# A change to a kernel

A Trainium2 kernel in Tile. Each change is traced through the code before it is run; then its result is given, and at the end why.

## The inputs

From the reference program:

~~~python
D_MODEL = 1024
BATCH = 1
SEQ = 2048
DEPTH = 1
GRID_W = 64
CTX_LEN = 256
D_MIX = D_MODEL
EPS = 1e-6
A_GROUPS = 4
A_WIDTH = D_MIX // 2
A_GROUP_DIM = A_WIDTH // A_GROUPS
CHUNK_A = 128
ROWS_PER_CHUNK = CHUNK_A // GRID_W
B_HEADS = 4
B_WIDTH = D_MIX - A_WIDTH
B_DV = B_WIDTH // B_HEADS
B_DK = B_DV // 2
B_KEY_WIDTH = B_HEADS * B_DK
GATE_RANK = 16
GATE_TAU = 16.0
CHUNK_B = 64
N_GROUPS = 8
EXPERTS_PER_GROUP = 8
N_EXPERTS = N_GROUPS * EXPERTS_PER_GROUP
TOP_K = 2
D_EXPERT = D_MODEL // 2
MOE_BLOCK = 128
OFF_AU = 0
OFF_AV = OFF_AU + A_WIDTH
OFF_BQ = OFF_AV + A_WIDTH
OFF_BR = OFF_BQ + B_KEY_WIDTH
OFF_BK = OFF_BR + B_WIDTH
OFF_BV = OFF_BK + B_KEY_WIDTH
OFF_BG = OFF_BV + B_WIDTH
D_IN = OFF_BG + 2 * GATE_RANK
kernel_name = 'hymba_gmlp_gla_hmoe_dit'
_drawn_inputs = setup_inputs
def setup_inputs(seed: int = 0) -> dict:
    key = jax.random.key(seed)
    ks = jax.random.split(key, 32)
    L, D = DEPTH, D_MODEL
    nrm = lambda k, shape, s: jax.random.normal(k, shape, jnp.float32) * s
    return {
        'x': nrm(ks[0], (BATCH, SEQ, D), 1.0),
        'c': nrm(ks[1], (BATCH, D), 1.0),
        'ctx': nrm(ks[2], (BATCH, CTX_LEN, D), 1.0),
        'c_ctx': nrm(ks[3], (D,), 1.0),
        'w_mod': nrm(ks[4], (L, D, 6 * D), 0.5 * D ** -0.5),
        'b_mod': nrm(ks[5], (L, 6 * D), 0.01),
        'g_norm1': 1.0 + nrm(ks[6], (L, D), 0.01),
        'w_in': nrm(ks[7], (L, D, D_IN), D ** -0.5),
        'ln_v_g': 1.0 + nrm(ks[8], (L, A_WIDTH), 0.01),
        'ln_v_b': nrm(ks[9], (L, A_WIDTH), 0.01),
        'w_sp': nrm(ks[10], (L, A_GROUPS, CHUNK_A, CHUNK_A), CHUNK_A ** -0.5),
        'b_sp': 1.0 + nrm(ks[11], (L, A_GROUPS, CHUNK_A), 0.01),
        'w_gate_up': nrm(ks[12], (L, 2, GATE_RANK, B_KEY_WIDTH), GATE_RANK ** -0.5),
        'b_gate': nrm(ks[13], (L, 2, B_KEY_WIDTH), 0.01),
        'g_gla': 1.0 + nrm(ks[14], (L, B_WIDTH), 0.01),
        'w_out': nrm(ks[15], (L, D_MIX, D), D_MIX ** -0.5),
        'g_norm2': 1.0 + nrm(ks[16], (L, D), 0.01),
        'w_router_g': nrm(ks[17], (L, D, N_GROUPS), D ** -0.5),
        'b_router_g': nrm(ks[18], (L, N_GROUPS), 0.01),
        'w_router_e': nrm(ks[19], (L, D, N_EXPERTS), D ** -0.5),
        'b_router_e': nrm(ks[20], (L, N_EXPERTS), 0.01),
        'w1': nrm(ks[21], (L, N_EXPERTS, D, D_EXPERT), D ** -0.5),
        'w3': nrm(ks[22], (L, N_EXPERTS, D, D_EXPERT), D ** -0.5),
        'w2': nrm(ks[23], (L, N_EXPERTS, D_EXPERT, D), D_EXPERT ** -0.5),
        'g_final': 1.0 + nrm(ks[24], (D,), 0.01),
    }
def setup_inputs(seed=0):
    import zlib
    import numpy as np
    out = dict(_drawn_inputs(seed))
    spreads = {}
    factors = {'ctx': 6.405,
     'c_ctx': 8.0,
     'b_mod': 4.192,
     'g_norm1': 8.0,
     'ln_v_g': 8.0,
     'ln_v_b': 8.0,
     'b_sp': 8.0,
     'b_gate': 8.0,
     'g_gla': 8.0,
     'g_norm2': 8.0,
     'b_router_g': 8.0,
     'b_router_e': 25.258,
     'g_final': 31.505}
    for name, (base, spread) in spreads.items():
        noise = np.random.default_rng([zlib.crc32(name.encode()), seed]).standard_normal(out[name].shape)
        drawn = base * np.exp(spread * noise) if base else spread * noise
        out[name] = __import__('jax').numpy.asarray(drawn.astype(out[name].dtype))
    for name, factor in factors.items():
        out[name] = (out[name] * factor).astype(out[name].dtype)
    return out
~~~

## The kernel

This version passes the check below. Parts that the changes do not touch are left out, as marked.

~~~python
from contextlib import ExitStack
import concourse.bass as bass
import concourse.tile as tile
from concourse import mybir
from concourse._compat import with_exitstack
F32 = mybir.dt.float32
F32R = mybir.dt.float32r
BF = mybir.dt.bfloat16
I32 = mybir.dt.int32
U32 = mybir.dt.uint32
AF = mybir.ActivationFunctionType
OP = mybir.AluOpType
AX = mybir.AxisListType
P = 128
S, D, LC = 2048, 1024, 256
KD = D // P
NT, NCT = S // P, LC // P
NP, NCP = NT // 2, NCT // 2
H, DK, DV, CB = 4, 64, 128, 64
G, NE, EG, F = 8, 64, 8, 512
KF = F // P
EPS = 1e-6
RS_C = 2.0 ** -65.56
@with_exitstack
def kernel_body(ctx: ExitStack, tc: tile.TileContext, a: dict, out: bass.AP):
    nc = tc.nc
    vec, act, pool, pe, sp = nc.vector, nc.scalar, nc.gpsimd, nc.tensor, nc.sync
    ctx.enter_context(tc.manual_schedule())
    const = ctx.enter_context(tc.tile_pool(name="const", bufs=1))
    dram = ctx.enter_context(tc.tile_pool(name="dram", bufs=1, space=bass.MemoryType.DRAM))
    ps1 = ExitStack()
    psp = ps1.enter_context(tc.tile_pool(name="ps", bufs=1, space=bass.MemoryType.PSUM))
    wa = ctx.enter_context(tc.tile_pool(name="wa", bufs=14))
    wb = ctx.enter_context(tc.tile_pool(name="wb", bufs=16))
    p1s = ExitStack()
    p1k = p1s.enter_context(tc.tile_pool(name="p1k", bufs=1))
    p1x = p1s.enter_context(tc.tile_pool(name="p1x", bufs=4))
    NB = {"tp": 2, "mm": 4, "aux": 2}
    def pt(tag, shape, name):
        return psp.tile(list(shape), F32, name=name, tag=tag, bufs=NB[tag])
    def dt(name, shape):
        return dram.tile(list(shape), F32, name=name)
# ... lines 43 to 49 left out
    bcD = dt("bcD", [4, D])
    tabD = dt("tabD", [NE * S, 2])
    def rsqrt(sm, dst, src, scale, n):
        x = sm.tile([P, n], F32, name="rs_x", tag=f"rs_x{n}", bufs=2)
        t = sm.tile([P, n], F32, name="rs_t", tag=f"rs_t{n}", bufs=2)
        vec.tensor_scalar(x, src, scale, EPS, op0=OP.mult, op1=OP.add)
        vec.tensor_scalar(t.bitcast(I32), x.bitcast(I32), 1, 0x7FFFFFFF,
                          op0=OP.logical_shift_right, op1=OP.bitwise_xor)
        vec.tensor_scalar(dst, t, RS_C, None, op0=OP.mult)
        for _ in range(3):
            vec.scalar_tensor_tensor(t, dst, -0.5, dst, op0=OP.mult, op1=OP.mult)
            vec.tensor_tensor(t, t, x, op=OP.mult)
            vec.scalar_tensor_tensor(dst, t, 1.5, dst, op0=OP.add, op1=OP.mult)
    def split_w(raw, hi, lo):
        act.activation(hi, raw, AF.Copy)
        vec.tensor_tensor(lo, raw, hi.bitcast(F32), op=OP.subtract)
    def mm3(o, lh, ll, wh, wl, start, stop):
        pe.matmul(o, lh, wh, start=start, stop=False)
        pe.matmul(o, lh, wl, start=False, stop=False)
        pe.matmul(o, ll, wh, start=False, stop=stop)
    def wraw(stg, src, n, per, cols, tag="x", bufs=2):
        out_ = []
        for k0 in range(0, n, per):
            m = min(per, n - k0)
            raw = stg.tile([P, m, cols], F32, name="raw", tag=tag, bufs=bufs)
            sp.dma_start(out=raw, in_=src[:, k0:k0 + m])
            out_.append(raw)
        return out_
    def wsplit1(raw, wp, hs, ls):
        m, cols = raw.shape[1], raw.shape[2]
        hi = wp.tile([P, m, cols], F32R, name="hi", tag="w")
        lo = wp.tile([P, m, cols], F32R, name="lo", tag="w")
        split_w(raw, hi, lo)
        hs += [hi[:, i] for i in range(m)]
        ls += [lo[:, i] for i in range(m)]
    def cload(name, shape, src=None, dt=F32, p=const):
        t = p.tile(list(shape), dt, name=name)
        sp.dma_start(out=t, in_=a[name] if src is None else src)
        return t
    es = ExitStack()
    wk = es.enter_context(tc.tile_pool(name="p1a", bufs=1))
    XT = {}
    def xload(pr):
        isc = pr < 0
        XT[pr] = []
        for t in range(2):
            x = wk.tile([P, D], F32, name="x", tag="x", bufs=2)
            r0 = (2 * (pr + NCP if isc else pr) + t) * P
            sp.dma_start(out=x, in_=(a["ctx"] if isc else a["x"])[r0:r0 + P])
            XT[pr].append(x)
    cs = cload("cs", [P, KD, 2])
    sig = const.tile([P, KD, 2], F32, name="sig")
    act.activation(sig, cs, AF.Silu)
    aT = const.tile([P, KD, 2], F32, name="aT")
    shT = const.tile([P, KD, 2], F32, name="shT")
    mrow = wa.tile([2, 2, 512], F32, name="mrow0", tag="w"), wa.tile([2, 2, 512], F32, name="mrow1", tag="w")
    bmod = wa.tile([2, D], F32, name="bmod0", tag="w"), wa.tile([2, D], F32, name="bmod1", tag="w")
    mtile = [wb.tile([P, D], F32, name="wt", tag="w") for _ in range(2 * KD)]
# ... lines 108 to 110 left out
        sp.dma_start(out=mtile[i], in_=a["w_modA"][i // KD, i % KD])
# ... lines 112 to 115 left out
    sp.dma_start(out=bmod[1], in_=a["b_mod"][:, D:2 * D].to_broadcast([2, D]))
    g1T = cload("g1T", [P, KD], p=p1k)
    cst = cload("cst", [P, 7 * P])
    ident, tri_f, tri_b, str_f, str_b, low, ones = (cst[:, i * P:(i + 1) * P] for i in range(7))
    raw_v = wraw(wb, a["w_v"], KD, 2, 512, "w", 16)
    trs = wk.tile([P, 4, P], F32R, name="trs")
# ... lines 122 to 124 left out
    wuw = wk.tile([98, H, 2, DK], F32, name="wuw", tag="la")
# ... lines 126 to 130 left out
        sp.dma_start(out=wuw[96:98, :, d, :],
                     in_=a["b_gate"][d:d + 1].rearrange("r (h k) -> r h k", h=H).to_broadcast([2, H, DK]))
    wuw = wuw.rearrange("r h d k -> r (h d k)")
    wup = wk.tile([98, 512], F32R, name="wup")
    wuh = wk.tile([98, 512], F32R, name="wuh", tag="lah")
    isb = wk.tile([98, 2], F32, name="isb")
# ... lines 137 to 140 left out
    dec = p1k.tile([P, 2 * (NT + NCT), H], F32, name="dec")
    qh, ql, rh, rl = [], [], [], []
    kgh, kgl, vh, vl, uh, ul, ah, al = ([] for _ in range(8))
    zgT = [wk.tile([98, P], F32R, name=f"zgT{i}") for i in range(2)]
    for z in zgT:
        vec.memset(z[96:98].bitcast(F32), 1.0)
    sf = [wk.tile([64, 512], F32, name=f"sf{i}") for i in range(2)]
    vec.memset(sf[0], 0.0)
    tt = wk.tile([P, 4, P], F32, name="tt")
    wsp = wk.tile([P, 4, P], F32, name="wsp")
    lng = wk.tile([P, 4], F32, name="lng")
    nsf = 0
    SSQ = {}
    def xsq(pr):
        ss = SSQ[pr] = wk.tile([P, 2], F32, name="ss", tag="ss")
        for t in range(2):
            sq = wk.tile([P, D], BF, name="sq", tag="ke")
            act.activation(sq, XT[pr][t], AF.Square, accum_out=ss[:, t:t + 1])
    def xnorm(pr):
        rs = wk.tile([P, 2], F32, name="rs", tag="rs")
        rsqrt(wk, rs, SSQ[pr], 1.0 / D, 2)
        for t in range(2):
            vec.tensor_scalar(XT[pr][t], XT[pr][t], rs[:, t:t + 1], None, op0=OP.mult)
    XH, XL = {}, {}
    def xhl_new(pr, g):
        for X, n in ((XH, "xh"), (XL, "xl")):
            if g == 0:
                X[pr] = []
            X[pr].append(p1x.tile([P, 2, 256], F32R, name=n, tag=n))
        return XH[pr][-1], XL[pr][-1]
    def xtr(pr, g):
# ... lines 172 to 178 left out
        xf = wk.tile([P, 2, 256], F32, name="xf", tag="xf", bufs=2)
# ... lines 180 to 187 left out
    LHL = {}
    KG, PV, KZ, VV, LA, PB, PR, KDt, KE = ({} for _ in range(9))
    def lhs(pr, t, k):
        ts = slice(t * P, (t + 1) * P)
        return XH[pr][k // 2][:, k % 2, ts], XL[pr][k // 2][:, k % 2, ts]
    def kv_mm(pr, t, k0, k1):
        ti = 2 * pr + t
# ... lines 195 to 201 left out
        if k1 == KD:
            kz = KZ[ti] = wk.tile([P, 352], F32, name="kz", tag="kz", bufs=2)
            act.activation(kz[:, 0:288], KG[ti], AF.Copy)
            zh = wk.tile([P, 32], F32R, name="zh", tag="zh")
# ... lines 206 to 208 left out
            VV[ti] = wk.tile([P, 512], F32, name="vv", tag="vv", bufs=2)
# ... lines 210 to 212 left out
    def zg_t(ti):
        pz = pt("tp", [96, P], "pz")
        pe.transpose(pz, KZ[ti][:, 256:352], ident)
        vec.tensor_copy(zgT[ti % 2][0:96], pz)
    def lg_mm(ti):
        lg = pt("aux", [P, 512], "lg")
        pe.matmul(lg, zgT[ti % 2], wup, start=True, stop=True)
        LA[ti] = wk.tile([P, 512], F32, name="la", tag="la")
        e1 = wk.tile([P, 512], F32, name="e1", tag="e1")
        act.activation(e1, lg, AF.Abs)
        act.activation(e1, e1, AF.Exp, scale=-1.0)
        act.activation(e1, e1, AF.Ln, bias=1.0)
        vec.scalar_tensor_tensor(LA[ti], lg, 0.0, e1, op0=OP.min, op1=OP.subtract)
        LHL[ti] = [wk.tile([P, 512], F32R, name=n, tag=n) for n in ("lah", "lal")]
        split_w(LA[ti], *LHL[ti])
    def pb_mm(ti):
# ... lines 229 to 232 left out
        def sums(ps, tri):
            for d in range(2):
                for i in range(2):
                    pe.matmul(ps[:, d], tri[d], lav[i][:, d], start=i == 0, stop=i == 1)
# ... lines 237 to 245 left out
        if not isc:
            en = wk.tile([P, 2, H, DK], F32, name="en", tag="e1")
            act.activation(en, pb, AF.Exp, scale=-1.0)
            KE[ti] = wk.tile([P, H, 2, DK], F32, name="ke", tag="ke")
            for d in range(2):
                vec.tensor_tensor(KE[ti][:, :, d], kk, en[:, d], op=OP.mult)
        er = wk.tile([P, 2, H, DK], F32, name="er", tag="er")
        act.activation(er, pr_, AF.Exp)
        KDt[ti] = wk.tile([P, H, 2, DK], F32, name="kd", tag="kd")
        for d in range(2):
            vec.tensor_tensor(KDt[ti][:, :, d], kk, er[:, d], op=OP.mult)
        if not isc:
            eb = wk.tile([P, 512], F32, name="eb", tag="lal")
# ... lines 259 to 261 left out
    def pk_tr(ti):
        pk = pt("tp", [P, 512], "pk")
        for h in range(H):
            pe.transpose(pk[:, h * P:(h + 1) * P], KE[ti][:, h].rearrange("p d k -> p (d k)"), ident)
        kt = wk.tile([P, 512], F32, name="kt", tag="er")
        vec.tensor_copy(kt, pk)
        pool.dma_start(out=kveD[ti, :, 0:512], in_=kt)
    def pkv_mm(ti):
        nonlocal nsf
        ci = 2 * (ti + NCT)
        for c in range(2):
# ... lines 273 to 282 left out
            kb = wk.tile([P, 512], F32, name="kb", tag="kb", bufs=2)
# ... lines 284 to 289 left out
    sc = [p1k.tile([P, 512], F32, name=f"sc{i}") for i in range(2)]
    pool.memset(sc[0][64:128], 0.0)
    nsb = 0
    def back(ci, tag="kbb"):
        nonlocal nsb
        s0, s1 = sc[nsb % len(sc)], sc[(nsb + 1) % len(sc)]
        nsb += 1
        kb = wk.tile([P, 512], F32, name="kbb", tag=tag, bufs=2)
        sp.dma_start(out=kb[64:128], in_=kvbD[ci])
        for h in range(H):
            hs = slice(h * P, (h + 1) * P)
            pool.tensor_scalar(s1[64:128, hs], s0[64:128, hs], dec[64:128, ci, h:h + 1], None, op0=OP.mult)
        pool.tensor_tensor(s1[64:128], s1[64:128], kb[64:128], op=OP.add)
    T = NT - 1
    PU, PAV, GU, GA = {}, {}, {}, {}
    def u_mm(pr, cp, i):
        if i == 0:
            PU[pr, cp] = pt("mm", [P, 2, 256], "pu")
        cs_ = slice((2 * cp + i) * P, (2 * cp + i + 1) * P)
        for k in range(KD):
            mm3(PU[pr, cp][:, i], uh[k][:, cs_], ul[k][:, cs_], XH[pr][k // 2][:, k % 2], XL[pr][k // 2][:, k % 2],
                k == 0, k == KD - 1)
    def u_gelu(pr, cp):
        GU[cp] = wk.tile([P, 2, 256], F32, name="gu", tag="gu", bufs=2)
        act.activation(GU[cp], PU[pr, cp], AF.Gelu_apprx_tanh)
    def av_mm(pr, t, k0, k1):
        if k0 == 0:
            PAV[t] = pt("mm", [P, 512], "pav")
        for k in range(k0, k1):
            lh, ll = lhs(pr, t, k)
            mm3(PAV[t], lh, ll, ah[k], al[k], k == 0, k == KD - 1)
    def av_ln(t):
        ga = GA[t] = wk.tile([P, 4, P], F32, name="ga", tag="ga", bufs=2)
        act.activation(ga, PAV[t], AF.Gelu_apprx_tanh)
        st = wk.tile([P, 4, 6], F32, name="st", tag="st")
        mv = wk.tile([P, 4, 2], F32, name="mv", tag="mv")
# ... lines 326 to 329 left out
        rs = wk.tile([P, 4], F32, name="rs4", tag="rs4")
# ... lines 331 to 333 left out
    def psx_mm(pr, t):
        ti, ga = 2 * pr + t, GA[t]
# ... lines 336 to 339 left out
        if ti < T:
            mf = wk.tile([P, 4, P], F32, name="mf", tag="mf")
        else:
            mf = wb.tile([P, 4, P], F32, name="mf", tag="w")
# ... lines 344 to 380 left out
    def ua_load(i):
        src, k = (a["w_u"], i) if i < KD else (a["w_av"], i - KD)
        raw = wk.tile([P, 512], F32, name="raw", tag="gu" if i % 4 < 2 else "ga", bufs=2)
        sp.dma_start(out=raw, in_=src[:, k])
        raw_ua.append(raw)
    def ua_split(i):
        hs, ls = (uh, ul) if i < 4 else (ah, al)
        hi = wb.tile([P, 2, 512], F32R, name="hi", tag="w")
        lo = wb.tile([P, 2, 512], F32R, name="lo", tag="w")
        for j in range(2):
            split_w(raw_ua[2 * i + j], hi[:, j], lo[:, j])
            hs.append(hi[:, j])
            ls.append(lo[:, j])
    lnb = wk.tile([P, 512], F32, name="lnb", tag="er")
    bsp = wk.tile([1, 512], F32, name="bsp", tag="mf")
    sp.dma_start(out=wsp, in_=a["w_spT"])
    sp.dma_start(out=lng, in_=a["lngT"])
    sp.dma_start(out=lnb, in_=a["ln_v_b"].to_broadcast([P, 512]))
    sp.dma_start(out=bsp, in_=a["b_sp"])
# ... lines 400 to 498 left out
    QP, RP, KVE, SS = {}, {}, {}, {T: [None, None]}
    def c_s0(ti, c):
        SS[ti][c] = sc[nsb % len(sc)]
        sp.dma_start(out=SS[ti][c][0:64], in_=sD[2 * ti + c])
    def c_kv(ti):
        if ti == T:
            KVE[ti] = [wb.tile([P, 512], F32, name=f"kve{i}", tag="w") for i in range(3)]
        else:
            KVE[ti] = [wk.tile([P, 512], F32, name=f"kve{i}", tag=f"kve{i}", bufs=2) for i in range(3)]
        for i in (2, 0, 1):
            sp.dma_start(out=KVE[ti][i], in_=kveD[ti, :, i * 512:(i + 1) * 512])
    def q_mm(ti):
        QP[ti] = pt("mm", [P, 256], "pq")
        for k in range(KD):
            mm3(QP[ti], *lhs(ti // 2, ti % 2, k), qh[k], ql[k], k == 0, k == KD - 1)
    def r_mm(ti, k0, k1):
        if k0 == 0:
            RP[ti] = pt("mm", [P, 512], "prr")
        for k in range(k0, k1):
            mm3(RP[ti], *lhs(ti // 2, ti % 2, k), rh[k], rl[k], k == 0, k == KD - 1)
# ... lines 519 to 533 left out
    W, WT = {}, []
    NW, NR = 25, 28
    def wload(n):
        for m in range(len(W), min(n, len(seq))):
            if m < NR:
                WT.append((wa if m < 14 else wb if m < NW else wk).tile([P, D], F32, name=f"we{m}", tag="w" if m < NW else f"we{m}"))
            e, k = seq[m]
            W[e, k] = WT[m % NR]
            sp.dma_start(out=W[e, k], in_=a["w_e"][e, :, k * D:(k + 1) * D])
    es = ExitStack()
    wk = es.enter_context(tc.tile_pool(name="p1c", bufs=1))
    atf = wk.tile([P, H, P], F32, name="atf")
    atb = wk.tile([P, H, P], F32, name="atb")
    pool.memset(atf, 0.0)
    pool.memset(atb, 0.0)
    sc += [wk.tile([P, 512], F32, name=f"sc{i}") for i in range(2, 5)]
    nsb = 1
    back(2 * (T + NCT))
    QE, QT, AT, SR, PO, BO, XF = ({} for _ in range(7))
    def c_x(pr):
        XF[pr] = []
        for i in range(2):
            xf = wk.tile([P, 4, 256], F32, name="xfc", tag="x", bufs=2)
            sp.dma_start(out=xf, in_=xD[pr, :, 4 * i:4 * i + 4])
            XF[pr].append(xf)
    def c_split(pr, g):
        split_w(XF[pr][g // 2][:, 2 * (g % 2):2 * (g % 2) + 2], *xhl_new(pr, g))
    def c_st(ti):
        SS[ti] = [None, None]
        for c in (1, 0):
            c_s0(ti, c)
            if 2 * ti + c:
                back(2 * (ti + NCT) + c)
    def c_q(ti):
        pq = QP[ti]
        qe = QE[ti] = wk.tile([P, H, 2, DK], F32, name="qe", tag="qe")
        ebv = KVE[ti][2].rearrange("p (d h k) -> p d h k", d=2, h=H)
        for d in range(2):
            vec.scalar_tensor_tensor(qe[:, :, d], pq.rearrange("p (h k) -> p h k", h=H), DK ** -0.5, ebv[:, d],
                                     op0=OP.mult, op1=OP.mult)
    def c_r(ti):
        SR[ti] = wk.tile([P, 512], F32, name="sr", tag="sr", bufs=2)
        act.activation(SR[ti], RP[ti], AF.Silu)
    def c_qt(ti):
        pqt = pt("tp", [P, H, P], "pqt")
        for h in range(H):
            pe.transpose(pqt[:, h], QE[ti][:, h].rearrange("p d k -> p (d k)"), ident)
        QT[ti] = wk.tile([P, H, P], F32, name="qt", tag="qt", bufs=2)
        act.activation(QT[ti], pqt, AF.Copy)
    def c_att(ti):
# ... lines 584 to 593 left out
        AT[ti] = wk.tile([P, H, P], F32, name="at", tag="at")
        vec.tensor_tensor(AT[ti], atf, atb, op=OP.add)
    def c_o(ti):
# ... lines 597 to 604 left out
        ss = wk.tile([P, H], F32, name="ss4", tag="ss4")
        jk = wk.tile([P, H, P], BF, name="jk", tag="jk")
        for h in range(H):
            act.activation(jk[:, h], po[:, h], AF.Square, accum_out=ss[:, h:h + 1])
        rs = wk.tile([P, H], F32, name="rs4c", tag="rs4c")
        rsqrt(wk, rs, ss, 1.0 / DV, H)
        bo = BO[ti] = wk.tile([P, H, P], F32, name="bo", tag="bo")
# ... lines 612 to 614 left out
    def c_bt(ti):
        pbt = pt("tp", [P, H, P], "pbt")
        for h in range(H):
            pe.transpose(pbt[:, h], BO[ti][:, h], ident)
        if ti:
            mf = wk.tile([P, H, P], F32, name="mfc", tag="mfc")
        else:
            mf = wa.tile([P, H, P], F32, name="mfc", tag="w")
        for h in range(H):
            act.activation(mf[:, h], pbt[:, h], AF.Copy, scale=ggl[:, h:h + 1])
        act.dma_start(out=mxD[ti, :, 4:8], in_=mf)
    MW, RO = {}, {}
    def mod2_load(i, pl=wb):
        for k in range(2 * i, 2 * i + 2):
            wt = MW[k // KD, k % KD] = pl.tile([P, D], F32, name="wt2", tag="w")
            sp.dma_start(out=wt, in_=a["w_modB"][k // KD, k % KD])
    macc = None
    g1b = wk.tile([P, D], F32, name="g1b")
    def mod2(i):
        nonlocal macc
        grp, k0 = i // 4, (i % 4) * 2
        if k0 == 0:
            macc = wk.tile([P, D], F32, name="macc", tag="macc") if grp < 3 else wa.tile([P, D], F32, name="macc", tag="w")
            vec.memset(macc, 0.0)
            sp.dma_start(out=macc[0:1], in_=a["b_mod"][:, (2 + grp) * D:(3 + grp) * D])
        for k in range(k0, k0 + 2):
            wt = MW.pop((grp, k))
            vec.scalar_tensor_tensor(macc, wt, sig[:, k, 0:1], macc, op0=OP.mult, op1=OP.add)
    def mod2_mm(i):
        grp, k0 = i // 4, (i % 4) * 2
        if k0 == 6:
            bct = g1b if grp == 0 else wa.tile([P, D], F32, name="bct", tag="w")
            if grp == 2:
                gn2 = wb.tile([P, D], F32, name="gn2", tag="w")
                sp.dma_start(out=gn2, in_=a["g_norm2"].to_broadcast([P, D]))
            for j in range(2):
                c = slice(j * 512, (j + 1) * 512)
                pm = pt("mm", [P, 512], "pm2")
                pe.matmul(pm, ones, macc[:, c], start=True, stop=True)
                if grp == 2:
                    vec.scalar_tensor_tensor(bct[:, c], pm, 1.0, gn2[:, c], op0=OP.add, op1=OP.mult)
                else:
                    vec.tensor_copy(bct[:, c], pm)
            if grp:
                pool.dma_start(out=bcD[grp:grp + 1], in_=bct[0:1])
    oh_, ol_ = [], []
    def wo_load(k):
        RO[k] = wa.tile([P, D], F32, name="rawo", tag="w")
        sp.dma_start(out=RO[k], in_=a["w_o"][:, k])
        pool.tensor_tensor(RO[k], RO[k], g1b, op=OP.mult)
    def wo(k):
        raw = RO.pop(k)
        hi = wb.tile([P, D], F32R, name="hi", tag="w")
        lo = wb.tile([P, D], F32R, name="lo", tag="w")
        split_w(raw, hi, lo)
        oh_.append(hi)
        ol_.append(lo)
    MX, MF, XR, PM = {}, [], {}, {}
    def d_x(ti, pl=None, tag="xd"):
        x = XR[ti] = (pl or wk).tile([P, D], F32, name="xd", tag=tag, **({} if pl else {"bufs": 2}))
        sp.dma_start(out=x, in_=a["x"][ti * P:(ti + 1) * P])
    def d_mm(ti, j, k0=0, k1=KD):
        mh, ml = MX[ti]
        c = slice(j * 512, (j + 1) * 512)
        if k0 == 0:
            PM[ti, j] = pt("mm", [P, 512], "pmx")
        pm = PM[ti, j]
        for k in range(k0, k1):
            mm3(pm, mh[:, k], ml[:, k], oh_[k][:, c], ol_[k][:, c], k == 0, k == KD - 1)
    NQ = 12
# ... lines 685 to 694 left out
    for it in range(NT):
        ti = T - it
# ... lines 697 to 734 left out
        if it == NT - 3:
            for i in range(2):
                mf = wk.tile([P, KD, P], F32, name="mfd", tag="x", bufs=2)
                sp.dma_start(out=mf, in_=mxD[T - i])
                MF.append(mf)
        if it == NT - 2:
            for i in range(2):
                MX[T - i] = [wa.tile([P, KD, P], F32R, name=f"mx{j}", tag="w") for j in range(2)]
# ... lines 743 to 749 left out
    coh = const.tile([P, NE], F32, name="coh")
    vec.memset(coh, 0.0)
    es = ExitStack()
    wk = es.enter_context(tc.tile_pool(name="p1d", bufs=1))
    bc = [wk.tile([P, D], F32, name=f"bc{i}") for i in range(2)]
    wr = wk.tile([P, KD, G + NE], F32, name="wr")
    br = wk.tile([P, G + NE], F32, name="br")
    iota = wk.tile([P, NE], F32, name="iota")
    HH, HN, HT = ({} for _ in range(3))
    def d_load(ti):
        mf = wk.tile([P, KD, P], F32, name="mfd", tag="x", bufs=2)
        sp.dma_start(out=mf, in_=mxD[ti])
        mh = wk.tile([P, KD, P], F32R, name="mhd", tag="mhd", bufs=2)
        ml = wk.tile([P, KD, P], F32R, name="mld", tag="mld", bufs=2)
        act.activation(mh, mf, AF.Copy)
        pool.tensor_tensor(ml, mf, mh.bitcast(F32), op=OP.subtract)
        MX[ti] = mh, ml
    for i in range(2):
        sp.dma_start(out=bc[i], in_=bcD[1 + i:2 + i].to_broadcast([P, D]))
    sh2b, a2b = bc
    pos = wk.tile([P, 2 * P], F32, name="pos")
    pool.iota(pos, pattern=[[1, 2 * P]], base=0, channel_multiplier=0, allow_small_or_imprecise_dtypes=True)
    tok1 = wk.tile([P, NT], F32, name="tok1")
    pool.iota(tok1, pattern=[[P, NT]], base=1, channel_multiplier=1, allow_small_or_imprecise_dtypes=True)
    off = wk.tile([P, 1], F32, name="off")
    vec.tensor_scalar(off, tok1[:, 0:1], float(S), None, op0=OP.add)
    sp.dma_start(out=wr, in_=a["w_r72"])
    sh2T = wk.tile([P, KD], F32, name="sh2T")
    br2 = wk.tile([P, G + NE], F32, name="br2")
    sp.dma_start(out=iota, in_=a["iota"])
    sp.dma_start(out=br, in_=a["b_r72"].to_broadcast([P, G + NE]))
    ti_f = wk.tile([P, 512, 2], F32, name="ti_f", tag="ht")
# ... lines 782 to 787 left out
    tok = wk.tile([P, NT], F32, name="tok")
    pool.iota(tok, pattern=[[P, NT]], base=0, channel_multiplier=1, allow_small_or_imprecise_dtypes=True)
    def d_mix(ti, j):
        if j == 0:
            HH[ti] = wk.tile([P, D], F32, name="hd", tag="hd", bufs=2)
        c = slice(j * 512, (j + 1) * 512)
        if (ti, j) not in PM:
            d_mm(ti, j)
        vec.tensor_tensor(HH[ti][:, c], PM[ti, j], XR[ti][:, c], op=OP.add)
    def d_norm(ti):
        h = HH[ti]
        pool.dma_start(out=accD[ti * P:(ti + 1) * P], in_=h)
        ss = wk.tile([P, 1], F32, name="ssd", tag="ssd")
        hn = HN[ti] = wk.tile([P, D], F32, name="hn", tag="hn")
# ... lines 802 to 806 left out
        rs = wk.tile([P, 1], F32, name="rsd", tag="rsd")
        rsqrt(wk, rs, ss, 1.0 / D, 1)
        vec.scalar_tensor_tensor(hn, h, rs, a2b, op0=OP.mult, op1=OP.mult)
        pool.tensor_tensor(hn, hn, sh2b, op=OP.add)
        pool.dma_start(out=hnD[ti * P:(ti + 1) * P], in_=hn)
    def d_norm0(ss):
        rs = wk.tile([P, 1], F32, name="rsd", tag="rsd")
        rsqrt(wk, rs, ss, 1.0 / D, 1)
        act.activation(XR[0], HN[0], AF.Copy, scale=rs)
        pool.tensor_tensor(XR[0], XR[0], sh2b, op=OP.add)
        pool.dma_start(out=hnD[0:P], in_=XR[0])
        return rs
    def d_tr(ti):
        ht = HT[ti] = wk.tile([P, KD, P], F32, name="ht", tag="ht")
        for q in range(2):
            tp = pt("tp", [P, 4, P], "tpd")
            for i in range(4):
                c = 4 * q + i
                pe.transpose(tp[:, i], HN[ti][:, c * P:(c + 1) * P], ident)
            act.activation(ht[:, 4 * q:4 * q + 4], tp, AF.Copy)
    RT = {}
    sm = lambda n, w=1, dt=F32: wk.tile([P, w], dt, name=n, tag=n)
    PL = {}
    def d_logit(ti):
        pl = PL[ti] = pt("aux", [P, G + NE], "pl")
        for k in range(KD):
            pe.matmul(pl, HT[ti][:, k], wr[:, k], start=k == 0, stop=k == KD - 1)
    def d_route(ti, rs=None):
        L = wk.tile([P, G + NE], F32, name="L", tag="L")
        if rs is None:
            vec.tensor_tensor(L, PL[ti], br, op=OP.add)
        else:
            vec.scalar_tensor_tensor(L, PL[ti], rs, br2, op0=OP.mult, op1=OP.add)
        gm, gi, gif = sm("gm", 8), sm("gi", 8, U32), sm("gif")
        vec.max(gm, L[:, 0:8])
        vec.max_index(gi, gm, L[:, 0:8])
        vec.tensor_copy(gif, gi[:, 0:1])
        nm, se, eg = sm("nm"), sm("se"), sm("eg", 8)
        og, mk = sm("og", 8), wk.tile([P, G, EG], F32, name="mk", tag="mk")
        vec.tensor_scalar(og, iota[:, 0:8], gif, None, op0=OP.is_equal)
        vec.tensor_scalar(nm, gm[:, 0:1], -1.0, None, op0=OP.mult)
        act.activation(eg, L[:, 0:8], AF.Exp, bias=nm, accum_out=se)
        vec.tensor_tensor(mk, L[:, 8:72].rearrange("p (g e) -> p g e", g=G),
                          og[:, :, None].to_broadcast([P, G, EG]), op=OP.mult)
        le = sm("le", 8)
        vec.tensor_reduce(le, mk.rearrange("p g e -> p e g"), axis=AX.X, op=OP.add)
        m1, i1, f = sm("m1", 8), sm("i1", 8, U32), sm("f", 2)
        vec.max(m1, le)
        vec.max_index(i1, m1, le)
        vec.tensor_copy(f[:, 0:1], i1[:, 0:1])
        o1, le2 = sm("o1", 8), sm("le2", 8)
        vec.tensor_scalar(o1, iota[:, 0:8], f[:, 0:1], None, op0=OP.is_equal)
        vec.scalar_tensor_tensor(le2, o1, -3.0e38, le, op0=OP.mult, op1=OP.add)
        m2, i2 = sm("m2", 8), sm("i2", 8, U32)
        vec.max(m2, le2)
        vec.max_index(i2, m2, le2)
        vec.tensor_copy(f[:, 1:2], i2[:, 0:1])
        df, e2, ef = sm("df"), sm("e2"), sm("ef", 2)
        vec.tensor_tensor(df, m2[:, 0:1], m1[:, 0:1], op=OP.subtract)
        act.activation(e2, df, AF.Exp)
        vec.scalar_tensor_tensor(ef, gif.to_broadcast([P, 2]), 8.0, f, op0=OP.mult, op1=OP.add)
        oh = wk.tile([P, 2, NE], F32, name="oh", tag="oh")
        vec.tensor_tensor(oh, iota[:, None, :].to_broadcast([P, 2, NE]), ef[:, :, None].to_broadcast([P, 2, NE]),
                          op=OP.is_equal)
        ot = wk.tile([P, NE], F32, name="ot", tag="ot")
        vec.tensor_tensor(ot, oh[:, 0], oh[:, 1], op=OP.add)
        RT[ti] = e2, se, ot, oh, ef
    def d_rank(ti):
        e2, se, ot, oh, ef = RT[ti]
        dn = sm("dn")
        prk = pt("aux", [P, NE], "prk")
        pe.matmul(prk, low, ot, start=True, stop=False)
        pe.matmul(prk, ones, coh, start=False, stop=True)
        pair = const.tile([P, 2, 2], F32, name="pair", tag="pair", bufs=3)
        pool.tensor_copy(pair[:, :, 0], tok[:, ti:ti + 1].to_broadcast([P, 2]))
        what = wk.tile([P, 2, 2, NE], F32, name="what", tag="what")
        act.activation(what[:, :, 0], oh, AF.Copy, scale=tok1[:, ti:ti + 1])
        vec.scalar_tensor_tensor(dn, e2, 1.0, se, op0=OP.add, op1=OP.mult)
        vec.reciprocal(pair[:, 0, 1:2], dn)
        vec.tensor_tensor(pair[:, 1, 1:2], pair[:, 0, 1:2], e2, op=OP.mult)
        for i in range(2):
            act.activation(what[:, i, 1], oh[:, i], AF.Copy, scale=pair[:, i, 1:2])
        rk, at = sm("rk", 2), wk.tile([P, 2, 2 * P], F32, name="at", tag="at")
        ri = const.tile([P, 2], I32, name="ri", tag="ri", bufs=3)
        prod = wk.tile([P, 2, NE], F32, name="prod", tag="prod")
        vec.tensor_tensor(prod, oh, prk[:, None, :].to_broadcast([P, 2, NE]), op=OP.mult)
        vec.tensor_tensor(coh, coh, ot, op=OP.add)
        vec.tensor_reduce(rk, prod, axis=AX.X, op=OP.add)
        for i in range(2):
            vec.tensor_scalar(at[:, i], pos, rk[:, i:i + 1], None, op0=OP.is_equal)
        vec.scalar_tensor_tensor(ri, ef, float(S), rk, op0=OP.mult, op1=OP.add)
        SC[ti], TB[ti] = (ri, pair), (at, what)
    def d_tab(ti):
        at, what = TB[ti]
        for i in range(2):
            for b in range(2):
                pe.matmul(slots[:, b].rearrange("p i e -> p (i e)"), at[:, i, b * P:(b + 1) * P],
                          what[:, i].rearrange("p i e -> p (i e)"), start=False,
                          stop=ti == 0 and i == 1 and b == 1, skip_group_check=True)
    def d_scat(ti):
        ri, pair = SC[ti]
        for i in range(2):
            pool.indirect_dma_start(out=tabD, out_offset=bass.IndirectOffsetOnAxis(ap=ri[:, i:i + 1], axis=0),
                                    in_=pair[:, i], in_offset=None)
    SC, TB = {}, {}
    TRK = 5
    for it in range(NT):
        ti = T - it
# ... lines 915 to 923 left out
        if 4 <= it < 11:
            wload(2 * (it - 3))
        d_mix(ti, 0)
        if it >= 3:
            d_rank(ti + 3)
            d_scat(ti + 3)
        if it >= 2:
            d_logit(ti + 2)
            d_route(ti + 2)
        if ti == 0:
            d_mm(0, 1, 0, 4)
            d_tr(1)
            d_tab(3)
            d_rank(2)
            d_scat(2)
            d_mm(0, 1, 4, KD)
            d_logit(1)
        d_mix(ti, 1)
        if it >= 3 and ti:
            d_tab(ti + 3)
        if it and ti:
            d_tr(ti + 1)
        ss = d_norm(ti)
        if it == 0:
            d_load(T - 2)
            sp.dma_start(out=sh2T, in_=bcD[1:2].rearrange("o (k p) -> p (o k)", p=P))
        if it == 2:
            HT[-1] = wa.tile([P, KD, P], F32, name="ht", tag="w")
            pool.tensor_copy(HT[-1], sh2T[:, :, None].to_broadcast([P, KD, P]))
        if it == 3:
            d_logit(-1)
# ... lines 955 to 957 left out
        if it == 4:
            mod2_mm(NQ + 3)
    d_tab(2)
    d_tr(0)
    d_route(1)
    d_logit(0)
    rs0 = d_norm0(ss)
    d_rank(1)
    d_tab(1)
    d_route(0, rs0)
    d_rank(0)
    d_tab(0)
    xgr = [wb.tile([P, D], F32R, name=f"xg{i}", tag="w") for i in range(3)]
    xqr = [wb.tile([P, D], F32R, name="xq0", tag="w")]
    for x in xgr + xqr:
        pool.memset(x.bitcast(F32), 0.0)
    y2 = wb.tile([P, D], F32, name="y2", tag="w")
    wload(NW)
    NB2 = 2 * NE
    idx = const.tile([P, NB2], I32, name="idx")
    gate = const.tile([P, NB2], F32, name="gate")
    none = wk.tile([P, 2, NE], F32, name="none")
# ... lines 980 to 983 left out
    nblk = const.tile([1, NE], I32, name="nblk")
    which = const.tile([1, NE + 1], I32, name="which")
    ps1.close()
    es = ExitStack()
    psp = es.enter_context(tc.tile_pool(name="pse", bufs=2, space=bass.MemoryType.PSUM))
    wk = es.enter_context(tc.tile_pool(name="moe", bufs=1))
    g2b = wk.tile([P, D], F32, name="g2b")
    col = lambda t, e: t[:, e:e + 1]
    def gath(x, ix):
        pool.indirect_dma_start(out=x, out_offset=None, in_=hnD,
                                in_offset=bass.IndirectOffsetOnAxis(ap=ix, axis=0),
                                bounds_check=S - 1, oob_is_err=False)
    xqr.append(wk.tile([P, D], F32R, name="xq1"))
    xg, xq = ([x.bitcast(F32) for x in xs] for xs in (xgr, xqr))
    for e in range(3):
        gath(xg[e], col(idx, e))
    pool.memset(xq[1], 0.0)
    d_scat(1)
    d_scat(0)
    wload(NR)
    sp.dma_start(out=g2b, in_=bcD[3:4].to_broadcast([P, D]))
    pc = psp.tile([P, NE], F32, name="pc", tag="th")
    pe.matmul(pc, ones, coh, start=True, stop=True)
    ci_ = wk.tile([1, NE], I32, name="ci_")
    vec.tensor_scalar(ci_, pc[0:1], float(P - 1), None, op0=OP.add)
    vec.tensor_scalar(nblk, ci_, 7, None, op0=OP.logical_shift_right)
    mor = wk.tile([1, NE + 2], F32, name="mor", tag="sh2")
    pair = wk.tile([1, NE + 1], F32, name="pair", tag="she")
# ... lines 1012 to 1016 left out
    BOUND = "a count of at most S rows over blocks of P"
    xhl = [wk.tile([P, KD, P], F32R, name=n) for n in ("xhe", "xle")]
    def xprep(x, hl):
        xh, xl = hl
        tp = [psp.tile([P, 4, P], F32, name="tpe", tag="tpe") for _ in range(2)]
        for c in range(KD):
            pe.transpose(tp[c // 4][:, c % 4], x[:, c * P:(c + 1) * P], ident)
        for q in range(2):
            qs = slice(4 * q, 4 * q + 4)
            act.activation(xh[:, qs], tp[q], AF.Copy)
            vec.tensor_tensor(xl[:, qs], tp[q], xh[:, qs].bitcast(F32), op=OP.subtract)
        return hl
    def wsplit(raw, i, u, bufs):
        wh = wk.tile([P, 512], F32R, name="whe", tag="whe" + u, bufs=bufs)
        wl = wk.tile([P, 512], F32R, name="wle", tag="wle" + u, bufs=bufs)
        split_w(raw[:, i * 512:(i + 1) * 512], wh, wl)
        return wh, wl
    def splits(seq, n, split):
        pos = {v: i for i, v in enumerate(seq)}
        done, m = {}, 0
        def get(*v, n=n):
            nonlocal m
            if n == 0:
                return done[v]
            while m < min(pos[v] + n, len(seq)):
                done[seq[m]] = split(*seq[m])
                m += 1
            return done.pop(v) if n > 1 else None
        get.split = lambda: m // 2
        get.drop = done.pop
        return get
    LA, LX, LH, MID = 6, 3, 4, 2
    half = lambda l: [(e, k, i) for e, k in l for i in range(2)]
    ahead = splits(half(seq), LA, lambda e, k, i: wsplit(W[e, k], i, "", LA))
    def again(e, k0, k1):
        return splits(half([(e, k) for k in range(k0, k1)]), LX, lambda e, k, i: wsplit(W[e, k], i, "2", LX))
    def reload(e, k, i):
        wh = wk.tile([P, 512], F32R, name="whe", tag="whe2", bufs=LX)
        wl = wk.tile([P, 512], F32R, name="wle", tag="wle2", bufs=LX)
        raw = y2[:, F:]
        pool.dma_start(out=raw, in_=a["w_e"][e, :, k * D + i * 512:k * D + (i + 1) * 512])
        split_w(raw, wh, wl)
        return wh, wl
    def mm1(e, xx, ws=ahead, th=None):
        xh, xl = xx
        pa = [psp.tile([P, F], F32, name="pa", tag="pa") for _ in range(2)]
        for k in range(KD):
            if k == 2 and th is not None:
                hsplit(th, hx)
            for i in range(2):
                mm3(pa[i], xh[:, k], xl[:, k], *ws(e, k, i), k == 0, k == KD - 1)
        return pa
    def glu(pa, sh=None):
        if sh is None:
            sh = wk.tile([P, F], F32, name="she", tag="she")
        act.activation(sh, pa[0], AF.Silu)
        vec.tensor_tensor(sh, sh, pa[1], op=OP.mult)
        return sh
    hx = [wk.tile([P, KF, P], F32R, name=n) for n in ("hhe", "hle")]
    def hprep(sh, hx, tag="pa"):
        th = psp.tile([P, KF, P], F32, name="th", tag=tag)
        for i in range(KF):
            pe.transpose(th[:, i], sh[:, i * P:(i + 1) * P], ident)
        if hx is not None:
            hsplit(th, hx)
        return th
    def hsplit(th, hx):
        hh, hl = hx
        act.activation(hh, th, AF.Copy)
        vec.tensor_tensor(hl, th, hh.bitcast(F32), op=OP.subtract)
    def mm2(e, hx, py, k0, k1, ws=ahead):
        hh, hl = hx
        for k in range(k0, k1):
            for i in range(2):
                mm3(py[i], hh[:, k], hl[:, k], *ws(e, KD + k, i), k == 0, k == KF - 1)
    def pyt(tag="py"):
        return [psp.tile([P, 512], F32, name="py", tag=tag) for _ in range(2)]
    def yevac(py, gt, y=None):
        if y is None:
            y = wk.tile([P, D], F32, name="ye", tag="ye")
        for i in range(2):
            act.activation(y[:, i * 512:(i + 1) * 512], py[i], AF.Copy, scale=gt)
        pool.tensor_tensor(y, y, g2b, op=OP.mult)
        return y
    def scat(y, ix):
        pool.indirect_dma_start(out=accD, out_offset=bass.IndirectOffsetOnAxis(ap=ix, axis=0),
                                in_=y, in_offset=None, bounds_check=S - 1, oob_is_err=False,
                                compute_op=OP.add)
    sh2 = wk.tile([P, F], F32, name="sh2", tag="sh2")
    hx2 = [wk.tile([P, KF, P], F32R, name=n) for n in ("hh2", "hl2")]
    def more(e):
        n = nc.values_load(nblk[0:1, e:e + 1], engines=[mybir.EngineType.Pool], min_val=0, max_val=S // P,
                           skip_runtime_bounds_check_because=BOUND)
        with tc.If(n > 1, preferred_fallthrough_block=False):
            gath(xq[e % 2], col(idx, NE + e))
    def extra1(e, x, ws, sh, mid=None):
        xh, xl = (t.rearrange("p (k n) -> p k n", k=KD) for t in (xgr[e % 3], xqr[e % 2]))
        tp = [psp.tile([P, 4, P], F32, name="tpx", tag="pa") for _ in range(2)]
# ... lines 1115 to 1125 left out
    def extra2(e, ws, ix, gt):
        py = pyt("pa")
        mm2(e, hx2, py, 0, KF, ws)
        scat(yevac(py, gt, y2), ix)
    def count(t, e, m):
        return nc.values_load(t[0:1, e:e + 1], min_val=0, max_val=m, skip_runtime_bounds_check_because=BOUND)
    def extras(e, w, mid=lambda: None):
        x = xq[(e + 1) % 2]
        with tc.If(w > 0, preferred_fallthrough_block=False) as some:
# ... lines 1135 to 1137 left out
            if e + 1 < NE:
                with tc.If(w < 3, preferred_fallthrough_block=True) as first:
                    extra1(e + 1, x, again(e + 1, 0, KD), sh2, mid)
                    n = count(nblk, e + 1, S // P)
                    with tc.If(n > 2, preferred_fallthrough_block=False):
                        with tc.For_i(2, n, 1) as i:
                            tb2 = wk.tile([P, 2], F32, name="tb2")
                            pool.dma_start(out=tb2, in_=tabD[bass.ds(i * P + (e + 1) * S, P)])
                            ix2 = wk.tile([P, 1], I32, name="ix2")
                            pool.tensor_copy(ix2, tb2[:, 0:1])
                            gath(x, ix2)
                            rl2 = lambda *v, n=0: None if n else reload(*v)
                            extra1(e + 1, x, rl2, y2[:, 0:F])
                            extra2(e + 1, rl2, ix2, tb2[:, 1:2])
                        hprep(sh2, hx2)
# ... lines 1153 to 1160 left out
    ahead(0, 2, 1, n=1)
    sh = glu(mm1(0, xprep(xg[0], xhl)))
    xx = xprep(xg[1], xhl)
    th = hprep(sh, None, "th")
    extras(-1, count(which, 0, 3))
    done = KD
    wload(min(done, ahead.split()) + NR)
    gath(xg[0], col(idx, 3))
    more(2)
    for e in range(NE):
# ... lines 1171 to 1174 left out
        py = pyt()
        w = count(which, e + 1, 3)
        mm2(e, hx, py, 0, 1, lambda e, k, i: ahead(e, k, i, n=LH - i))
        extras(e, w, lambda: mm2(e, hx, py, 1, MID, lambda *v: ahead(*v, n=0)))
        for k in range(1, MID):
# ... lines 1180 to 1198 left out
    with tc.tile_pool(name="fin", bufs=1) as wk:
        gf = wk.tile([P, D], F32, name="gf")
        hf = [wk.tile([P, D], F32, name=f"hf{i}") for i in range(NT)]
        for h, ti in zip(hf, range(NT)):
# ... lines 1203 to 1205 left out
        for g in range(0, NT, 2):
            ss = wk.tile([P, 2], F32, name="ssf", tag="ssf", bufs=2)
            for i in range(2):
                sq = wk.tile([P, D], BF, name="sqf", tag="sqf")
                act.activation(sq, hf[g + i], AF.Square, accum_out=ss[:, i:i + 1])
            rs = wk.tile([P, 2], F32, name="rsf", tag="rsf", bufs=2)
# ... lines 1212 to 1216 left out
def _layout(inp):
    import numpy as np
    A = {k: np.asarray(v) for k, v in inp.items()}
# ... lines 1220 to 1248 left out
    same = j // CB == i // CB
# ... lines 1250 to 1255 left out
    z["iota"] = np.tile(np.arange(NE, dtype=np.float32), (P, 1))
    return {k: np.ascontiguousarray(v) for k, v in z.items()}
def kernel(**inputs):
# ... lines 1259 to 1265 left out
    for name, v in z.items():
        arrays[f"in_{name}_dram"] = v
        aps[name] = nc.dram_tensor(f"in_{name}_dram", v.shape, mybir.dt.from_np(v.dtype), kind="ExternalInput").ap()
    out = nc.dram_tensor("out_0_dram", (S, D), F32, kind="ExternalOutput").ap()
# ... lines 1270 to 1274 left out
~~~

## The check

Each version is built for the chip and then run in the instruction-level simulator with its race detector on. The run must end, and the outputs must be finite and agree with the reference within bounds. A version can fail by a data race, a semaphore race, a deadlock, NaN or inf, wrong values, a read of memory that it has not written, or a refusal by the build. The simulator fills memory that was never written with NaN and refuses most reads of bytes that still belong to an earlier tile. Tile gives a tile its slot at its first write; tiles of one tag take their slots in the order in which the code first writes them, while other ready work may be reordered; a deadlock over slots is found when the kernel is built. The race detector takes semaphore waits and drains, with what follows from them, as order. Queue order serves between TensorE's matmuls and transposes, except in the row-tile case below; on another engine it does not order a compute instruction's write after an earlier compute instruction's read, whatever the distance. It also counts as data races, when nothing orders them, two engines on one PSUM bank and 32-partition quadrant, reads included; two matmuls from different row tiles of one tiling mode into one bank and quadrant; and two Pool instructions in which different Q7 cores both read or both write the same 16 partitions, the cores being counted from each operand's start partition. A wait on an engine's compute instruction covers its earlier compute instructions. Most reads of SBUF or PSUM bytes last written under another tensor's name are refused, padding included.

## Change 1, to the kernel above

~~~diff
--- before.py
+++ after.py
@@ -1,4 +1,5 @@
 from contextlib import ExitStack
+from itertools import zip_longest
 import concourse.bass as bass
 import concourse.tile as tile
 from concourse import mybir
@@ -533,13 +534,13 @@
         seq += [(e, KD + k) for k in range(KF)]
     W, WT = {}, []
     NW, NR = 25, 28
-    def wload(n):
+    def wload(n, eng=sp):
         for m in range(len(W), min(n, len(seq))):
             if m < NR:
                 WT.append((wa if m < 14 else wb if m < NW else wk).tile([P, D], F32, name=f"we{m}", tag="w" if m < NW else f"we{m}"))
             e, k = seq[m]
             W[e, k] = WT[m % NR]
-            sp.dma_start(out=W[e, k], in_=a["w_e"][e, :, k * D:(k + 1) * D])
+            eng.dma_start(out=W[e, k], in_=a["w_e"][e, :, k * D:(k + 1) * D])
     es = ExitStack()
     wk = es.enter_context(tc.tile_pool(name="p1c", bufs=1))
     atf = wk.tile([P, H, P], F32, name="atf")
@@ -825,77 +826,115 @@
                 pe.transpose(tp[:, i], HN[ti][:, c * P:(c + 1) * P], ident)
             act.activation(ht[:, 4 * q:4 * q + 4], tp, AF.Copy)
     RT = {}
-    sm = lambda n, w=1, dt=F32: wk.tile([P, w], dt, name=n, tag=n)
+    sm = lambda n, w=1, dt=F32: wk.tile([P, w], dt, name=n, tag=n, bufs=2)
     PL = {}
     def d_logit(ti):
         pl = PL[ti] = pt("aux", [P, G + NE], "pl")
         for k in range(KD):
             pe.matmul(pl, HT[ti][:, k], wr[:, k], start=k == 0, stop=k == KD - 1)
-    def d_route(ti, rs=None):
-        L = wk.tile([P, G + NE], F32, name="L", tag="L")
+    def g_route(ti, rs=None):
+        L = wk.tile([P, G + NE], F32, name="L", tag="L", bufs=2)
         if rs is None:
             vec.tensor_tensor(L, PL[ti], br, op=OP.add)
+            yield
         else:
             vec.scalar_tensor_tensor(L, PL[ti], rs, br2, op0=OP.mult, op1=OP.add)
+            yield
         gm, gi, gif = sm("gm", 8), sm("gi", 8, U32), sm("gif")
         vec.max(gm, L[:, 0:8])
+        yield
         vec.max_index(gi, gm, L[:, 0:8])
+        yield
         vec.tensor_copy(gif, gi[:, 0:1])
+        yield
         nm, se, eg = sm("nm"), sm("se"), sm("eg", 8)
-        og, mk = sm("og", 8), wk.tile([P, G, EG], F32, name="mk", tag="mk")
+        og, mk = sm("og", 8), wk.tile([P, G, EG], F32, name="mk", tag="mk", bufs=2)
         vec.tensor_scalar(og, iota[:, 0:8], gif, None, op0=OP.is_equal)
+        yield
         vec.tensor_scalar(nm, gm[:, 0:1], -1.0, None, op0=OP.mult)
+        yield
         act.activation(eg, L[:, 0:8], AF.Exp, bias=nm, accum_out=se)
         vec.tensor_tensor(mk, L[:, 8:72].rearrange("p (g e) -> p g e", g=G),
                           og[:, :, None].to_broadcast([P, G, EG]), op=OP.mult)
+        yield
         le = sm("le", 8)
         vec.tensor_reduce(le, mk.rearrange("p g e -> p e g"), axis=AX.X, op=OP.add)
+        yield
         m1, i1, f = sm("m1", 8), sm("i1", 8, U32), sm("f", 2)
         vec.max(m1, le)
+        yield
         vec.max_index(i1, m1, le)
+        yield
         vec.tensor_copy(f[:, 0:1], i1[:, 0:1])
+        yield
         o1, le2 = sm("o1", 8), sm("le2", 8)
         vec.tensor_scalar(o1, iota[:, 0:8], f[:, 0:1], None, op0=OP.is_equal)
+        yield
         vec.scalar_tensor_tensor(le2, o1, -3.0e38, le, op0=OP.mult, op1=OP.add)
+        yield
         m2, i2 = sm("m2", 8), sm("i2", 8, U32)
         vec.max(m2, le2)
+        yield
         vec.max_index(i2, m2, le2)
+        yield
         vec.tensor_copy(f[:, 1:2], i2[:, 0:1])
+        yield
         df, e2, ef = sm("df"), sm("e2"), sm("ef", 2)
         vec.tensor_tensor(df, m2[:, 0:1], m1[:, 0:1], op=OP.subtract)
+        yield
         act.activation(e2, df, AF.Exp)
         vec.scalar_tensor_tensor(ef, gif.to_broadcast([P, 2]), 8.0, f, op0=OP.mult, op1=OP.add)
-        oh = wk.tile([P, 2, NE], F32, name="oh", tag="oh")
+        yield
+        oh = wk.tile([P, 2, NE], F32, name="oh", tag="oh", bufs=2)
         vec.tensor_tensor(oh, iota[:, None, :].to_broadcast([P, 2, NE]), ef[:, :, None].to_broadcast([P, 2, NE]),
                           op=OP.is_equal)
-        ot = wk.tile([P, NE], F32, name="ot", tag="ot")
+        yield
+        ot = wk.tile([P, NE], F32, name="ot", tag="ot", bufs=2)
         vec.tensor_tensor(ot, oh[:, 0], oh[:, 1], op=OP.add)
+        yield
         RT[ti] = e2, se, ot, oh, ef
-    def d_rank(ti):
+    def g_rank(ti, *more_):
         e2, se, ot, oh, ef = RT[ti]
         dn = sm("dn")
         prk = pt("aux", [P, NE], "prk")
         pe.matmul(prk, low, ot, start=True, stop=False)
+        for m in more_:
+            pe.matmul(prk, ones, m, start=False, stop=False)
         pe.matmul(prk, ones, coh, start=False, stop=True)
         pair = const.tile([P, 2, 2], F32, name="pair", tag="pair", bufs=3)
         pool.tensor_copy(pair[:, :, 0], tok[:, ti:ti + 1].to_broadcast([P, 2]))
-        what = wk.tile([P, 2, 2, NE], F32, name="what", tag="what")
+        what = wk.tile([P, 2, 2, NE], F32, name="what", tag="what", bufs=2)
         act.activation(what[:, :, 0], oh, AF.Copy, scale=tok1[:, ti:ti + 1])
         vec.scalar_tensor_tensor(dn, e2, 1.0, se, op0=OP.add, op1=OP.mult)
+        yield
         vec.reciprocal(pair[:, 0, 1:2], dn)
+        yield
         vec.tensor_tensor(pair[:, 1, 1:2], pair[:, 0, 1:2], e2, op=OP.mult)
+        yield
         for i in range(2):
             act.activation(what[:, i, 1], oh[:, i], AF.Copy, scale=pair[:, i, 1:2])
-        rk, at = sm("rk", 2), wk.tile([P, 2, 2 * P], F32, name="at", tag="at")
+        rk, at = sm("rk", 2), wk.tile([P, 2, 2 * P], F32, name="at", tag="at", bufs=2)
         ri = const.tile([P, 2], I32, name="ri", tag="ri", bufs=3)
-        prod = wk.tile([P, 2, NE], F32, name="prod", tag="prod")
+        prod = wk.tile([P, 2, NE], F32, name="prod", tag="prod", bufs=2)
         vec.tensor_tensor(prod, oh, prk[:, None, :].to_broadcast([P, 2, NE]), op=OP.mult)
+        yield
         vec.tensor_tensor(coh, coh, ot, op=OP.add)
+        yield
         vec.tensor_reduce(rk, prod, axis=AX.X, op=OP.add)
+        yield
         for i in range(2):
             vec.tensor_scalar(at[:, i], pos, rk[:, i:i + 1], None, op0=OP.is_equal)
+            yield
         vec.scalar_tensor_tensor(ri, ef, float(S), rk, op0=OP.mult, op1=OP.add)
+        yield
         SC[ti], TB[ti] = (ri, pair), (at, what)
+    def lanes(*gs):
+        for _ in zip_longest(*gs):
+            pass
+    def d_route(ti):
+        lanes(g_route(ti))
+    def d_rank(ti):
+        lanes(g_rank(ti))
     def d_tab(ti):
         at, what = TB[ti]
         for i in range(2):
@@ -935,7 +974,6 @@
             d_tr(1)
             d_tab(3)
             d_rank(2)
-            d_scat(2)
             d_mm(0, 1, 4, KD)
             d_logit(1)
         d_mix(ti, 1)
@@ -958,20 +996,18 @@
         if it == 4:
             mod2_mm(NQ + 3)
     d_tab(2)
+    xgr = [wb.tile([P, D], F32R, name=f"xg{i}", tag="w") for i in range(3)]
+    xqr = [wb.tile([P, D], F32R, name="xq0", tag="w")]
+    y2 = wb.tile([P, D], F32, name="y2", tag="w")
     d_tr(0)
-    d_route(1)
     d_logit(0)
     rs0 = d_norm0(ss)
-    d_rank(1)
-    d_tab(1)
-    d_route(0, rs0)
-    d_rank(0)
-    d_tab(0)
-    xgr = [wb.tile([P, D], F32R, name=f"xg{i}", tag="w") for i in range(3)]
-    xqr = [wb.tile([P, D], F32R, name="xq0", tag="w")]
     for x in xgr + xqr:
         pool.memset(x.bitcast(F32), 0.0)
-    y2 = wb.tile([P, D], F32, name="y2", tag="w")
+    lanes(g_route(1), g_route(0, rs0))
+    lanes(g_rank(1), g_rank(0, RT[1][2]))
+    d_tab(1)
+    d_tab(0)
     wload(NW)
     NB2 = 2 * NE
     idx = const.tile([P, NB2], I32, name="idx")
@@ -998,10 +1034,10 @@
     for e in range(3):
         gath(xg[e], col(idx, e))
     pool.memset(xq[1], 0.0)
-    d_scat(1)
-    d_scat(0)
-    wload(NR)
-    sp.dma_start(out=g2b, in_=bcD[3:4].to_broadcast([P, D]))
+    wload(NR, pool)
+    pool.dma_start(out=g2b, in_=bcD[3:4].to_broadcast([P, D]))
+    for ti in (2, 1, 0):
+        d_scat(ti)
     pc = psp.tile([P, NE], F32, name="pc", tag="th")
     pe.matmul(pc, ones, coh, start=True, stop=True)
     ci_ = wk.tile([1, NE], I32, name="ci_")
@@ -1045,7 +1081,7 @@
         get.split = lambda: m // 2
         get.drop = done.pop
         return get
-    LA, LX, LH, MID = 6, 3, 4, 2
+    LA, LX, LH, MID = 5, 3, 4, 2
     half = lambda l: [(e, k, i) for e, k in l for i in range(2)]
     ahead = splits(half(seq), LA, lambda e, k, i: wsplit(W[e, k], i, "", LA))
     def again(e, k0, k1):
~~~

### Trace

1. The diff in order:
   - Import: `zip_longest`, Python only.
   - `wload(n, eng=sp)`: the issuing queue of the expert-weight DMAs. Touches W/WT tiles.
   - `sm`, `L`, `mk`, `oh`, `ot`, `what`, `at`, `prod`: two slots per tag in pool p1d.
   - `g_route`, `g_rank`: generators; `g_rank` takes extra `ot` tiles as matmul operands into `prk` (PSUM tag "aux", 2 slots).
   - `lanes`, `d_route`, `d_rank`: drivers.
   - `d_scat(2)` leaves the last trip; `pair`/`ri` have 3 slots in const.
   - Tail: `xgr`, `xqr`, `y2` created earlier, memsets earlier; tokens tiles 1 and 0 routed and ranked interleaved.
   - `wload(NR, pool)` and the `g2b` load go to Pool; the three scatters follow.
   - `LA` 6 to 5: tags "whe" and "wle" lose one slot each, and the default lookahead of `ahead` shrinks.

2. Generators. Do all statements run? `lanes` exhausts each through `zip_longest`. The line `RT[ti] = e2, se, ot, oh, ef` stands after the last yield and runs on the final `next`. `RT[1][2]` is evaluated when the second `lanes` call is built, after the first has ended. `SC[ti], TB[ti] = ...` is reached likewise. In-loop calls pass one argument, so dropping `rs` from `d_route` breaks none. Closed by the bodies of `lanes`, `d_route` and `d_rank`.

3. Rank of tile 0. Formerly `coh` included `ot` of tile 1 when tile 0 was ranked. Now the first step of lane 1 issues `low*ot1`, `ones*coh`. The first step of lane 0 issues `low*ot0`, `ones*ot1` and `ones*coh`. Both precede `vec.tensor_tensor(coh, coh, ot, op=OP.add)`, several yields later. So tile 0 sees coh(2..15) + ot1, the same number. Start is set on `low` only and stop on `coh` only; each group is complete before the next begins. The two `coh` adds then run one after the other, and `pc` later sees both. Values hold.

4. PSUM "aux", two slots. First-write order near the end: prk3, pl2, prk2, pl1, pl0, prk1, prk0. pl1 takes pl2's slot, read by `d_route(2)` earlier in the code. pl0 takes prk2's, read by `prod` in `d_rank(2)`. prk1 and prk0 take the slots of pl1 and pl0, whose only readers are the first statements of the two route lanes, already issued. No cycle.

5. SBUF slots of the two lanes. RT[1] and RT[0] are live together: two `e2`, `se`, `ot`, `oh`, `ef`, matching `bufs=2`. The previous holders, tiles 3 and 2, had their last reads in `d_rank(3)` and `d_rank(2)`, both earlier. `at` and `what` of tiles 1 and 0 follow those of 3 and 2, whose readers `d_tab(3)` and `d_tab(2)` precede the lanes. Closed.

6. Delayed scatters. Can `pair` run out of its 3 slots? Before tile 2, the live ones are 5, 4, 3; `d_scat(5)`, `d_scat(4)` and `d_scat(3)` are all issued ahead of `d_rank(2)`. Tiles 2, 1, 0 then occupy all three until `for ti in (2, 1, 0): d_scat(ti)`. No fourth `const` tile of that tag follows; the later `pair` is a `wk` tile. The only printed read of `tabD` is in `extras`, later. Closed.

7. Early memsets. Pool "wb" has 16 slots, held near the end by the eight `oh_` and eight `ol_` tiles. Their last reader is `d_mm(0, 1, 4, KD)`, before the memsets. `we14` to `we24` are 11, plus `xg` 3, `xq0` and `y2`: 16. The fourth `xqr` element `xq1` still arrives after the memset loop and has its own memset. Closed on the printed lines.

8. Pool-issued loads. `pool.dma_start` of F32 to F32, DRAM to SBUF, is legal for the software path. `we25` to `we27` and `g2b` are written there under the same names. Nothing earlier on Pool waits on them. Closed.

9. Space. p1d grows by about 288+256+512+256+1024+2048+512 bytes plus small tiles; moe shrinks by 2 x 2048. The total cannot be formed, since many pools are partly hidden.

10. `LA = 5`. Does every caller of `ahead` stay within five live tiles? The default path: for position p it splits while `m < min(pos[v] + n, len(seq))`, so to p+5, after the matmuls of p-1 have been written in code. Tile p+4 reuses the slot of p-1. For p=0: splits 0 to 4; p=1: split 5 takes the slot of 0. Fine by itself.

11. The `LH` path: `n=LH - i` gives p+4 at i=0 and (p+1)+3 at i=1, so at most four tiles. The `n=0` path only reads `done`. With `MID = 2`, positions p+2 and p+3 are present. Within five.

12. The explicit call: `ahead(0, 2, 1, n=1)`. `half` lists (0,0,0), (0,0,1), (0,1,0), (0,1,1), (0,2,0), (0,2,1) as positions 0 to 5, given that `seq` starts with k ascending from expert 0; its first lines are left out, but `mm1` consumes in that order. The loop runs while `m < 5 + 1`: six splits. `n=1` pops none, and no matmul has been written yet. Before, six slots held exactly these six. Now `bufs=LA` is five.

13. Follow split 5. `whe` number 5 is first written by `act.activation(hi, raw, AF.Copy)` and needs the slot of `whe` number 0. That tile's last readers are the first matmuls of `mm1(0, xprep(xg[0], xhl))`, on the next line. These matmuls read `xh`, written by `act.activation(xh[:, qs], tp[q], AF.Copy)` in `xprep`, which stands behind split 5 on the Activation queue. The Trainium skill states ScalarE's queue is strict FIFO. So split 5 waits on matmul 0, which waits on the `xh` copy, which waits behind split 5. The same ring exists on VectorE: the `wle` subtraction of split 5 ahead of the `xl` subtraction.

14. Could reordering break the ring? The kernel enters `tc.manual_schedule()`, which is taken to keep the written order per engine. If ready work on ACT and DVE were let past the blocked split, `xprep` could go first and the ring would open. The hand-placed order throughout the code speaks against that, but it is the remaining uncertainty.

15. Weighing. The routing, ranking, scatter and memset moves all close on printed lines. The single fault is the literal `(0, 2, 1)` with six tiles against five slots: certain when order is kept, and met when the kernel is built, before any value is computed. The forecast is a deadlock over the "whe"/"wle" slots.

Verdict before the run: it deadlocks (chance of passing: 8 in 100).

### Result

The version deadlocked.

~~~text
DeadlockException: Deadlock detected!
Tile whe_11304 (needed by I-11306, InstActivation from kernel.py::65) is waiting for a slot of tag 'whe' (without tag= or offset=, a tile's tag is its name) of pool 'moe' (bufs=5); all of that tag's slots are held by whe_11284, whe_11288, whe_11292, whe_11296, whe_11300.
If the tiles on a line above must be live at the same time, raise bufs= for their tag or give some of them another tag.
  line 1306, in kernel: with _tile.TileContext(nc) as tc:
~~~

## Trying a fix

Steps 12 and 13 found it: `whe_11304` is the sixth split of `ahead(0, 2, 1, n=1)`, and `whe_11284` to `whe_11300` are the five before it, filling `bufs=5` ahead of their first matmul. The prefill must end at position 4, (0, 2, 0), which keeps `LA = 5`.

~~~diff
--- before.py
+++ after.py
@@ -1195,5 +1195,5 @@
     for e in range(2):
         more(e)
-    ahead(0, 2, 1, n=1)
+    ahead(0, 2, 0, n=1)
     sh = glu(mm1(0, xprep(xg[0], xhl)))
     xx = xprep(xg[1], xhl)
~~~

With n=1 the call splits while m < 4 + 1, so five tiles fill five slots. The sixth split then comes at position 1 inside `mm1`, after the `xprep` copies and the matmuls of position 0 are written, so the ring is gone for `whe` and `wle` alike. The risk is a second fault behind it: another fixed position in the left-out lines of the expert loop, the space total, or an ordering slip among the moved scatters and memsets. Chance of passing: 77 in 100.

The patched version passed the check.

The run confirms that five prefill splits fit and that nothing behind them fails the check; the patched version was not run on a chip. The patch cures the fault. It gives up one split of the prefill, now made inside `mm1` at position 1. "The prefill must end at position 4" is too strict: an earlier end fits five slots too, so position 4 is the latest. The risk named for left-out lines was a guess; none showed.

## Why change 1 failed

The rule is from the code and the message: splits may not outnumber the slots of their tag while the reader that frees a slot waits on work queued behind them, here the copies in `xprep`. `bufs` equals `LA` in `ahead`, so a smaller `LA` lowers that bound while a literal position in a call stays where it is. The earlier kernel had the same call, but `LA` of 6 gave six slots.

On a chip. The build stops while the instructions are being ordered, so no program exists and nothing reaches a chip.

The trace in hindsight. Steps 12 and 13 decided it, and their count and their ScalarE ring hold. The last sentence of step 13 is loose: the only reader of `wle` number 0 is `pe.matmul(o, lh, wl, start=False, stop=False)`, which reads `xh` and not `xl`, so the `wle` slots alone close no ring. The subtraction of split 5 is held because it reads `whe` number 5, whose slot waits also for `pe.matmul(o, ll, wh, start=False, stop=stop)`, and that one reads `xl`. The message names `whe` only. A false detail stands in step 7, "The fourth `xqr` element `xq1`"; `xqr` holds `xq0` and then `xq1`, so it is the second. Step 14 left open whether ready work could pass the blocked split; the result settles that it did not. Step 12's order of `seq` rested on left-out lines, and both runs fit it. Step 9's space total could not be formed; the patched version keeps that p1d growth and `LA` of 5, so space is settled by the pass.

To carry over. When a lookahead constant also sets a tag's slot count, recount every explicit prefetch call with literal indices: position plus `n`, less what is already released, must not exceed the new count where the reader that frees a slot waits on work queued behind the prefetch.
